# A change to a kernel

A Trainium2 kernel in raw Bass. Each change is traced through the code before it is run; then its result is given, and at the end why.

## The inputs

From the reference program:

~~~python
D_MODEL = 1024
BATCH = 1
SEQ = 512
DEPTH = 2
DEC_BATCH = 8
DEC_SEQ = 1
PAST_LEN = 2048
PAGE_SIZE = 128
PLE_DIM = 256
N_MIXERS = 2
N_A = (DEPTH + 1) // 2
N_B = DEPTH // 2
EPS = 1e-6
ML_HEADS = 4
ML_DV = D_MODEL // ML_HEADS
ML_DK = ML_DV // 2
ML_CHUNK = 64
ML_HK = ML_HEADS * ML_DK
ML_IN = 2 * ML_HK + 2 * D_MODEL + 2 * ML_HEADS
FORGET_BIAS = 3.0
SW_HEADS = 16
SW_KV_HEADS = 4
SW_HD = D_MODEL // SW_HEADS
SW_GROUP = SW_HEADS // SW_KV_HEADS
WINDOW = 128
SW_BLOCK = WINDOW
SW_IN = (SW_HEADS + 2 * SW_KV_HEADS) * SW_HD
ROPE_THETA = 10000.0
D_FF = 2816
CONV_W = 3
kernel_name = "hybrid_mlstm_swa_convffn_decode_step"
_drawn_inputs = setup_inputs
def setup_inputs(seed: int = 0) -> dict:
    key = jax.random.key(seed)
    ks = iter(jax.random.split(key, 32))
    def nrm(shape, scale=1.0):
        return jax.random.normal(next(ks), shape, jnp.float32) * scale
    nbuf = min(WINDOW, PAST_LEN)
    D = D_MODEL
    return {
        "x_prompt": nrm((BATCH, SEQ, D)),
        "x_sample": nrm((DEC_BATCH, DEC_SEQ, D)),
        "p_prompt": nrm((DEPTH, BATCH, SEQ, PLE_DIM)),
        "p_sample": nrm((DEPTH, DEC_BATCH, DEC_SEQ, PLE_DIM)),
        "state_mlstm_C": nrm((N_A, DEC_BATCH, ML_HEADS, ML_DK, ML_DV)),
        "state_mlstm_n": nrm((N_A, DEC_BATCH, ML_HEADS, ML_DK)),
        "state_mlstm_m": nrm((N_A, DEC_BATCH, ML_HEADS)),
        "cache_swa_k": nrm((N_B, DEC_BATCH, nbuf, SW_KV_HEADS, SW_HD)),
        "cache_swa_v": nrm((N_B, DEC_BATCH, nbuf, SW_KV_HEADS, SW_HD)),
        "state_conv": nrm((DEPTH, DEC_BATCH, CONV_W - 1, 2 * D_FF)),
        "g_pre_mix": 1.0 + nrm((DEPTH, D), 0.02),
        "g_post_mix": 1.0 + nrm((DEPTH, D), 0.02),
        "g_pre_ffn": 1.0 + nrm((DEPTH, D), 0.02),
        "g_post_ffn": 1.0 + nrm((DEPTH, D), 0.02),
        "g_ple": 1.0 + nrm((DEPTH, D), 0.02),
        "ml_w_in": nrm((N_A, D, ML_IN), D ** -0.5),
        "ml_b_gate": nrm((N_A, 2 * ML_HEADS), 0.1) + jnp.repeat(jnp.array([0.0, FORGET_BIAS], jnp.float32), ML_HEADS),
        "ml_w_out": nrm((N_A, D, D), D ** -0.5),
        "sw_w_in": nrm((N_B, D, SW_IN), D ** -0.5),
        "sw_sinks": nrm((N_B, SW_HEADS), 0.5),
        "sw_w_out": nrm((N_B, SW_HEADS * SW_HD, D), (SW_HEADS * SW_HD) ** -0.5),
        "ffn_w_up": nrm((DEPTH, D, 2 * D_FF), D ** -0.5),
        "ffn_conv_w": nrm((DEPTH, CONV_W, 2 * D_FF), CONV_W ** -0.5),
        "ffn_conv_b": nrm((DEPTH, 2 * D_FF), 0.02),
        "ffn_w_down": nrm((DEPTH, D_FF, D), D_FF ** -0.5),
        "ple_w_proj": nrm((DEPTH, PLE_DIM, D), PLE_DIM ** -0.5),
        "ple_w_gate": nrm((DEPTH, D, D), D ** -0.5),
    }
def setup_inputs(seed=0):
    import zlib
    import numpy as np
    out = dict(_drawn_inputs(seed))
    spreads = {}
    factors = {'g_post_ffn': 3.377, 'g_ple': 200.0, 'sw_sinks': 8.0}
    for name, (base, spread) in spreads.items():
        noise = np.random.default_rng([zlib.crc32(name.encode()), seed]).standard_normal(out[name].shape)
        drawn = base * np.exp(spread * noise) if base else spread * noise
        out[name] = __import__('jax').numpy.asarray(drawn.astype(out[name].dtype))
    for name, factor in factors.items():
        out[name] = (out[name] * factor).astype(out[name].dtype)
    return out
~~~

## The kernel

This version passes the check below. Parts that the changes do not touch are left out, as marked.

~~~python
from contextlib import ExitStack
import concourse.bass as bass
from concourse import mybir
F32 = mybir.dt.float32
F32R = mybir.dt.float32r
BF16 = mybir.dt.bfloat16
ALU = mybir.AluOpType
ACT = mybir.ActivationFunctionType
AXX = mybir.AxisListType.X
P = 128
D = 1024
KT = D // P
# ... lines 13 to 18 stand in the diff
DK_SCALE = float(P) ** -0.5
NB = SEQ // P
HD = 64
# ... lines 22 to 24 left out
PAST, WINDOW, THETA = 2048, 128, 10000.0
FT = 22
UP = 2 * FT
DKH = FT // 2
EKT = 2
# ... lines 30 to 36 left out
SPLIT = 3
STAGES = [("kv", 12, KT), ("qo", 12, KT), ("mout", KT, KT),
# ... lines 39 to 41 left out
ORDER = [name for name, _, _ in STAGES]
COUNT = {name: n for name, n, _ in STAGES}
DEPTHK = {name: k for name, _, k in STAGES}
CHUNK0, SLOT, USED, BEFORE = {}, {}, {}, {}
# ... lines 46 to 48 left out
LASTQ = COUNT["qkv"] - 1
# ... lines 50 to 52 left out
PIECES = (slice(0, HT), slice(HT, HT + HT // 2), slice(HT + HT // 2, T))
# ... lines 54 to 56 left out
for _s in ORDER:
    CHUNK0[_s] = _c
    for _k in range(COUNT[_s]):
# ... lines 60 to 63 left out
        elif _s[:2] == "up" and SPLIT <= _k < 2 * SPLIT:
            _slot = NRING + _k - SPLIT
        elif _s[:3] == "ple" and 1 <= _k <= NEXTRA:
            _slot = NRING + _k - 1
        else:
            _slot, _ring = _ring, (_ring + 1) % NRING
        SLOT[_c], BEFORE[_c] = _slot, _last.get(_slot)
# ... lines 71 to 76 stand in the diff
    READ0[_s], YREAD0[_s], ACC0[_s], MA0[_s] = _r, _y, _a, _m
    if _s in ("mout", "sout"):
        _y, _a, _m = _y + 2 * KT, _a + 2 * KT, _m + KT
    elif _s[:4] == "down":
# ... lines 81 to 97 left out
GROUPED = {sq: n + 1 for n, sq in enumerate(sq for sq in PREROOT if sq[0][:2] != "up" or sq[1])}
POST = {"up0": "mout", "ple0": "down0", "up1": "sout", "ple1": "down1"}
G_PRE_MIX, G_POST_MIX, G_PRE_FFN, G_POST_FFN, G_PLE = range(5)
C_IDENT, C_ONES, C_CAUSAL, C_BAND = 0, P, 2 * P, 3 * P
C_SEL = 5 * P
C_THREE = C_SEL + NH * P
C_EYE = C_THREE + DEC
C_ALL = C_EYE + DEC * DEC
SSTEP = 40
# ... lines 107 to 109 left out
        self.eng, self.sem, self.n = eng, sem, 0
# ... lines 111 to 116 left out
def build(nc, g):
    with ExitStack() as ctx:
        def at(name, shape, offset, dt=F32):
            return nc.alloc_sbuf_tensor_at(name, shape, dt, offset=offset)
# ... lines 121 to 133 left out
        def sem(name):
            return ctx.enter_context(nc.semaphore(name))
        def psum(name, shape):
            return ctx.enter_context(nc.psum_tensor(name, shape, F32))
# ... lines 138 to 146 stand in the diff
            wH.append(region(f"wH{i}", [P, blocks[i] * P], F32R))
            where = region.top
            wL.append(region(f"wL{i}", [P, blocks[i] * P], F32R))
            raw.append(at(f"raw{i}", [P, blocks[i] * P], where))
# ... lines 151 to 156 left out
        sq = sb("sq", [P, 2, T])
        acc = sb("acc", [P, T])
        rstd = sb("rstd", [P, T])
# ... lines 160 to 165 left out
        const = sb("const", [P, C_ALL])
# ... lines 167 to 169 left out
        sst = sb("sst", [P, 8])
        ident = const[:, C_IDENT:C_IDENT + P]
        ones = const[:, C_ONES:C_ONES + P]
        causal = const[:, C_CAUSAL:C_CAUSAL + P]
        band = const[:, C_BAND:C_BAND + 2 * P]
# ... lines 175 to 200 stand in the diff
        pwo = em("pwo", [P, KT, T])
# ... lines 202 to 204 left out
        y_ml = at("y_ml", [P, KT, T], ml.top)
# ... lines 206 to 214 left out
        ml.top = prob_end
# ... lines 216 to 280 left out
        sp = u[:, 0, 2:3 + WINDOW]
# ... lines 282 to 291 left out
        s_x_mid, s_const_rest = sem("x_middle_in"), sem("const_rest_in")
# ... lines 293 to 300 left out
        s_mm, s_read = sem("chunk_done"), sem("tile_read")
# ... lines 302 to 304 left out
        s_yr, s_dve, s_act = sem("y_read"), sem("dve_step"), sem("act_step")
# ... lines 306 to 311 left out
        s_c1, s_update, s_added = sem("conv_second"), sem("update_ready"), sem("update_added")
# ... lines 313 to 318 stand in the diff
        s_rows0, s_cols, s_dml, s_wcol = sem("gate_rows_zero"), sem("cols_ready"), sem("col_shift"), sem("wcol_ready")
# ... lines 320 to 338 left out
        s_vt, s_vtr, s_qp, s_sps, s_sz, s_se = (sem("v_turned"), sem("v_turn_read"), sem("qpad_ready"),
                                               sem("sample_scores"), sem("sample_shift"), sem("sample_exp"))
# ... lines 341 to 349 left out
        def tokens(q):
            return slice(q * HT, (q + 1) * HT)
        def ahead(stage, k):
            while k >= COUNT[stage]:
                stage, k = ORDER[ORDER.index(stage) + 1], k - COUNT[stage]
# ... lines 355 to 360 stand in the diff
            if stage[:2] == "up":
                return side if c == 2 else tile[c % 2 if c < SPLIT else (c + 1) % 2]
            if stage[:4] == "down":
                return tile[(c + 1) % 2]
            if stage[:3] == "ple":
                return side if c == 2 else tile[(c + 1) % 2 if c < SPLIT else c % 2]
            if stage == "kv":
                return (tile[0], tile[1], side, sums)[c] if c < SPLIT + 1 else tile[c % 2]
            if stage == "qkv" and c == 0:
                return side
            return tile[c % 2]
# ... lines 372 to 377 left out
        def p_bank(j):
            return (side, tile[0])[j % 2]
# ... lines 380 to 410 left out
        HALF = KT // 2 * P
        first_weights, front_in = [g.weights["kv"][c, :, 0:HALF] for c in range(2)], g.front
        @block.sync
        def _(sp):
# ... lines 415 to 422 left out
            def load(stage, k):
# ... lines 424 to 431 left out
                if stage == "mout" and k == NRING + 2:
                    sp.wait_ge(s_num, NB * NH)
                if stage == "mout" and k == NRING + 3:
                    sp.wait_ge(s_cps, 16)
                if stage == "mout" and k == NRING + 4:
                    sp.wait_ge(s_afin, NH + 1)
                    sp.wait_ge(s_out, 16 * 2)
                if stage[:3] == "ple" and k == 1:
                    sp.wait_ge(s_mm, CHUNK0["pw" + stage[3]])
                if stage == "sout" and k == NRING:
                    sp.wait_ge(s_pv, 4 * NB)
                    sp.wait_ge(s_out, 16 * STORED_L0)
                if stage == "sout" and k == KT - 1:
                    sp.wait_ge(s_spw, 1)
                sp.dma_start(raw[SLOT[c]][:, 0:DEPTHK[stage] * P], g.weights[stage][k]).then_inc(s_raw[SLOT[c]], 16)
            for stage in ORDER:
                for k in range(2 if stage == "kv" else 0, COUNT[stage]):
# ... lines 449 to 455 stand in the diff
            for i, piece in enumerate(PIECES):
                sp.wait_ge(s_h, 2 * KT + i)
                sp.dma_start(g.y[:, KT - 1, piece], h[:, KT - 1, piece]).then_inc(s_ystored, 16)
            sp.wait_ge(s_ystored, 16 * 6)
        def update(k):
# ... lines 461 to 467 stand in the diff
            made.did(nc.gpsimd.memset(maskedB[0:HD, :], NEG))
# ... lines 469 to 481 left out
            pool.wait_ge(s_mm, CHUNK0["qkv"] + 2)
# ... lines 483 to 522 left out
        def _(pool):
# ... lines 524 to 600 left out
            for layer in range(NL):
                up, down, ple = f"up{layer}", f"down{layer}", f"ple{layer}"
                if layer:
                    pool.wait_ge(s_hid, FT)
# ... lines 605 to 609 left out
                if layer == 0:
                    for i, (r0, r1) in enumerate(COPIES):
                        pool.wait_ge(s_mm, CHUNK0["up0"] + 4 * i + 4)
                        pool.dma_start(g.v_s[r0:r1], g.vc_in[r0 + 1:r1 + 1]).then_inc(s_out, 16)
                    pool.wait_ge(s_mm, CHUNK0["up0"] + 4 * len(COPIES) + 4)
                    pool.dma_start(g.conv_old, g.conv_prev[:, :, :, 1, :]).then_inc(s_out, 16)
                    stored += len(COPIES) + 1
                pool.wait_ge(s_hid, FT * (layer + 1))
                pool.dma_start(g.newrows[layer], newrows[:]).then_inc(s_out, 16)
# ... lines 619 to 624 stand in the diff
                        pool.dma_start(dst, src).then_inc(s_swc, 16)
                    band_and_sinks(pool)
# ... lines 627 to 630 left out
                    pool.wait_ge(s_vtr, 3)
# ... lines 632 to 637 stand in the diff
                    stored += 4
# ... lines 639 to 641 left out
        def _(act):
            chain = Chain(act, s_act)
            def high(stage, k):
# ... lines 645 to 647 left out
                nc.scalar.activation(wH[j][:, 0:n], raw[j][:, 0:n], ACT.Copy).then_inc(s_high, 1)
# ... lines 649 to 651 left out
            def root(stage, q, dst):
                act.wait_ge(s_ss, SUM[stage, q])
                nc.scalar.activation(dst[:, tokens(q)], sums[:, q, 0:HT], ACT.Sqrt, bias=eps[:, 0:1],
                                     scale=1.0 / D).then_inc(s_root, 1)
            def pre_root(stage, q):
                act.wait_ge(s_squ, KT + PREROOT[stage, q])
                nc.scalar.activation(rstd[:, tokens(q)], sums[:, q, 0:HT], ACT.Sqrt, bias=eps[:, 0:1],
                                     scale=1.0 / (32 * D if (stage, q) in GROUPED else D)).then_inc(s_rootp, 1)
            def group_sums(stage, q):
                act.wait_ge(s_psum, GROUPED[stage, q])
                nc.scalar.activation(square(stage, q, 0), sums[:, q, 0:HT], ACT.Copy).then_inc(s_psumr, 1)
            def inputs(stage, k, q, layer, norm):
                act.wait_ge(s_added, ADD0[POST[stage]] + KT * q + k + 1)
# ... lines 665 to 670 stand in the diff
                        act.wait_ge(s_ma, MA0[stage] + 1)
                    else:
                        act.wait_ge(s_mm, CHUNK0[stage] + COUNT[stage])
                    src, k, acc0 = bank(stage, c)[:, q, 0:HT], c, ACC0[stage] + 1
                else:
                    if q == 0:
                        act.wait_ge(s_ma, MA0[stage] + c + 1)
                    else:
                        act.wait_ge(s_mm, CHUNK0[stage] + c + 1)
                    src, k, acc0 = unit_bank(stage, c, q), c, ACC0[stage] + 1 + KT * q
# ... lines 681 to 683 left out
                nc.scalar.activation(sq[:, k % 2, tokens(q)], src, ACT.Square).then_inc(s_yr, 1)
            def first_high(c, half):
                act.wait_ge(s_raw[c] if half else s_raw0[c], 16)
                part = slice(half * HALF, (half + 1) * HALF)
# ... lines 688 to 693 left out
            for k in range(KT):
# ... lines 695 to 706 left out
                nc.scalar.activation(xH[:, k, :], h[:, k, :], ACT.Copy,
                                     scale=gains[:, 0, G_PRE_MIX, k:k + 1]).then_inc(s_xh, 1)
            for k in range(SQA):
                nc.scalar.activation(squares[:, k, :], h[:, k, :], ACT.Square).then_inc(s_sq, 1)
            high("kv", 2)
            act.wait_ge(s_part, 1)
            nc.scalar.activation(gpart[:], sums[:, 0, 0:HT], ACT.Copy).then_inc(s_gpart, 1)
            high("kv", 3)
            act.wait_ge(s_squ, KT)
            nc.scalar.activation(halves(rstd[:]), sums[:, :, 0:HT], ACT.Sqrt, bias=eps[:, 0:1],
                                 scale=1.0 / D).then_inc(s_root, 1)
            for c in range(COUNT["kv"]):
                if c == 0:
                    high("kv", 4)
                    act.wait_ge(s_nabs, 1)
                    chain.link(nc.scalar.activation(u[0:NH, 1, 0:T], u[0:NH, 1, 0:T], ACT.Exp))
# ... lines 723 to 728 stand in the diff
                    nc.scalar.activation(erow, brow[:], ACT.Exp, scale=-1.0).then_inc(s_rexp, 1)
# ... lines 730 to 732 left out
            def outer_product(b):
# ... lines 734 to 736 left out
                for n in range(NH):
                    row = vbc[:, b % 2, n * DV:(n + 1) * DV]
                    last = nc.scalar.activation(row, row, ACT.Copy, scale=ntmp[:, 0, n, b:b + 1])
                last.then_inc(s_outer, 1)
            def decays(n):
# ... lines 742 to 748 left out
                for j in range(NB):
                    block = slice(j * P, j * P + P)
                    last = nc.scalar.activation(prob[:, n % 2, block], cg[:, block], ACT.Exp, bias=acol[:, j, n:n + 1])
                last.then_inc(s_expd, 1)
            def numerators(n):
                for b in range(NB):
                    if b % 2 == 0:
                        act.wait_ge(s_den, 2 * n + b // 2 + 1)
                    nc.scalar.activation(ytok[n % 2][:, b, :], num_bank(b)[:, 0:DV], ACT.Copy,
                                         scale=rden[:, NB * (n % 2) + b:NB * (n % 2) + b + 1]).then_inc(s_nr, 1)
            def sigmoids(k0, k1):
                act.wait_ge(s_read, READ0["qo"] + NH + k1)
                nc.scalar.activation(kvq[:, NH + k0:NH + k1, :], kvq[:, NH + k0:NH + k1, :], ACT.Sigmoid).then_inc(s_sigo, 1)
            def x_high(n):
                act.wait_ge(s_afin, n + 2)
                for k in (2 * n, 2 * n + 1):
                    nc.scalar.activation(xH[:, k, :], o_tile(k), ACT.Copy).then_inc(s_xh, 1)
            for c in range(COUNT["qo"]):
# ... lines 767 to 771 left out
                if c == 9:
# ... lines 773 to 778 stand in the diff
                numerators(n)
# ... lines 780 to 785 left out
            def feed_forward(layer, mixer, y, beside):
                up, down, pw, ple = f"up{layer}", f"down{layer}", f"pw{layer}", f"ple{layer}"
# ... lines 788 to 826 left out
                def hid_high(p):
                    act.wait_ge(s_gated, FT * layer + p + 1)
                    nc.scalar.activation(touch[:], eps[:], ACT.Copy)
                    nc.scalar.activation(hidH[:, p, :], cv[:], ACT.Copy).then_inc(s_hh, 1)
                for c in range(UP):
                    if c > SPLIT:
                        high(*ahead(up, c + 2))
                    r, dst = c % 2, (cg, cv)[c % 2]
                    if r:
                        act.wait_ge(s_cc, UP * layer + c)
                        nc.scalar.activation(cg[:], cg[:], ACT.Silu).then_inc(s_silu, 1)
                        if c > 1:
# ... lines 839 to 844 stand in the diff
                hid_high(FT - 1)
                for c in range(COUNT[down] - 2):
                    high(down, c + 2)
                    if c == 4:
                        act.wait_ge(s_p, 16 * (layer + 1))
# ... lines 850 to 861 stand in the diff
                    for q in range(2):
                        if j % 4 == 3 and q == 1:
                            act.wait_ge(s_mm, CHUNK0[pw] + j // 4 + 1)
                        else:
                            act.wait_ge(s_pw, 2 * (KT - 1) * layer + 2 * j + q + 1 - j // 4)
                        nc.scalar.activation(pwo[:, j, tokens(q)], p_bank(j)[:, q, 0:HT], ACT.Copy).then_inc(s_pwr, 1)
# ... lines 868 to 903 left out
                pre_root(ple, 1)
# ... lines 905 to 910 stand in the diff
                    for i, piece in enumerate(PIECES):
                        act.wait_ge(s_read, READ0[ple] + KT + i)
                        nc.scalar.activation(sg[3][:, piece], sg[3][:, piece], ACT.Sigmoid).then_inc(s_sig, 1)
                def next_high(c):
                    if layer + 1 < NL:
                        act.wait_ge(s_h, KT * layer + c + 1)
                        nc.scalar.activation(pxH[:, c, :], h[:, c, :], ACT.Copy,
                                             scale=gains[:, layer + 1, G_PRE_MIX, c:c + 1]).then_inc(s_xh, 1)
                        if c >= 2:
                            act.wait_ge(s_acc, ACC0["qkv"] + c)
                        nc.scalar.activation(sq[:, c % 2, :], h[:, c, :], ACT.Square).then_inc(s_psq, 1)
# ... lines 922 to 939 left out
            def rotate(t):
                act.wait_ge(s_read, READ0["qkv"] + t + 1)
                if t > 3:
                    act.wait_ge(s_rotr, t - 3)
                for i in range(3):
                    rotate_part(t, i)
                rotate_part(t, 3).then_inc(s_rot, 1)
# ... lines 947 to 950 left out
            def exps(gi):
# ... lines 952 to 956 left out
                for c in range(4):
                    last = nc.scalar.activation(
# ... lines 959 to 980 left out
            def x_high_samples(c):
                if c == 5:
                    act.wait_ge(s_satt, 1)
                    nc.scalar.activation(xH[:, :, SEQ:T], att[:, :, SEQ:T], ACT.Copy).then_inc(s_xh, 1)
            for c in range(COUNT["qkv"]):
# ... lines 986 to 989 left out
                    exps(g)
# ... lines 991 to 1002 stand in the diff
                if gi + 1 < groups:
# ... lines 1004 to 1010 left out
            sample_exps()
# ... lines 1012 to 1031 stand in the diff
                c = CHUNK0[stage] + k0
                weights_ready(c)
                out = bank(stage, k0)
# ... lines 1035 to 1041 stand in the diff
            def free_after(stage, k0):
                r = READ0[stage]
                if stage == "kv":
                    if k0 == SPLIT:
                        pe.wait_ge(s_gread, 1)
                    else:
                        pe.wait_ge(s_read, r + (k0 - 3 if k0 < SPLIT + 3 else k0 - 1))
                elif stage[:2] == "up" or stage[:3] == "ple":
                    pe.wait_ge(s_read, r + (k0 - 2 if k0 < SPLIT + 2 else k0 - 1))
                elif r + k0 >= 2:
                    pe.wait_ge(s_read, r + k0 - 1)
            def square_group(stage, q, part):
                pe.wait_ge(s_sq, SQ0[stage] + KT * q + 4 * part + 4)
# ... lines 1055 to 1068 left out
            def y_sum(stage, q):
# ... lines 1070 to 1076 left out
                mm = nc.tensor.matmul(sums[:, q, 0:HT], ones, acc[:, tokens(q)], start=True, stop=whole)
                if whole:
                    mm.then_inc(s_ss, 1)
                    return
# ... lines 1081 to 1087 stand in the diff
                    mm = nc.tensor.matmul(sums[32 * j:32 * j + 32, 0, 0:HT], wg[:, k, :], h[:, k, tokens(q)],
                                          start=(k < 2), stop=(k >= KT - 2), skip_group_check=True)
# ... lines 1090 to 1092 left out
                    nc.tensor.matmul(bank("kv", c)[:, q, 0:HT], w[SLOT[c]][:, k * P:k * P + P], xpart[:, k, tokens(q)],
                                     start=start, stop=False)
            def first_tiles():
# ... lines 1096 to 1115 left out
                for k in range(2):
                    first_product(1, k, wH, xL)
                pe.wait_ge(s_low0, 2)
                for k in range(2):
                    first_product(1, k, wL, xH)
            def first_chunk(c, k0, k1):
# ... lines 1122 to 1128 stand in the diff
            for _ in range(6):
                nc.tensor.matmul(side[:, 1, 0:HT], spin[:, HT:HT + P], spin[:, 0:HT], start=True, stop=True)
# ... lines 1131 to 1159 left out
            def memory_query(b):
                pe.wait_ge(s_cnew, b + 1)
                for n in range(NH):
                    mm = nc.tensor.matmul(sums[32 * n:32 * n + DEC, 1, 0:DV], qmask[:, b % 2, n, :],
                                          cring[:, b % 2, n, :], start=b == 0, stop=b == DEC - 1,
                                          skip_group_check=True)
# ... lines 1166 to 1307 left out
            def feed_forward(layer, mixer, beside):
                up, down, pw, ple = f"up{layer}", f"down{layer}", f"pw{layer}", f"ple{layer}"
                mixer_units(mixer, 0, beside)
                def between(c, k):
# ... lines 1312 to 1328 left out
                for c in range(SPLIT):
                    second_half(up, c, 5, KT)
# ... lines 1331 to 1337 stand in the diff
                        if k0 == 0:
                            pe.wait_ge(s_hid, FT * layer + (part + 1) * DKH)
                        weights_ready(c)
                        if part == 0:
                            if k0 < 2:
                                pe.wait_ge(s_read, READ0[up] + UP - 1 + k0)
# ... lines 1344 to 1351 stand in the diff
                    out = bank(down, KT - 1)[:, q, 0:HT]
                    for part in range(2):
                        c = d0 + 2 * (KT - 1) + part
# ... lines 1355 to 1361 left out
                        if q == 1:
                            mm.then_inc(s_mm, 1)
# ... lines 1364 to 1366 left out
                for j in range(KT):
                    c, jj = CHUNK0[pw] + j // 4, j % 4
                    if jj == 0:
                        weights_ready(c)
                    for q in range(2):
# ... lines 1372 to 1378 stand in the diff
                    if j == 5:
                        square_group(ple, 0, 0)
                        square_group(ple, 0, 1)
                yd = YREAD0[down]
# ... lines 1383 to 1414 left out
            def window_scores(gi):
# ... lines 1416 to 1426 left out
                for e in range(2):
                    for half in range(2):
                        r = slice(HD * half, HD * half + HD)
                        m = 2 * n + e
                        k0 = max(HD * m - P, 0)
                        at0 = 1 if e == 0 and n > 0 else 0
                        nc.tensor.matmul(banks[half][:, e, at0 + 2 * HD - HD * m + k0:at0 + 3 * HD], queries[r, gp, m * P:m * P + P],
                                         qk[r, gp // 2, k0:HD * m + HD], start=e == 0, stop=False,
                                         skip_group_check=True)
# ... lines 1436 to 1521 left out
            def first_chunks():
# ... lines 1523 to 1529 stand in the diff
                tiles(0, 0, 7)
                free_after("qkv", 1)
                weights_ready(CHUNK0["qkv"] + 1)
# ... lines 1533 to 1542 left out
            for c in range(2, COUNT["qkv"]):
                g = c - FIRST
                def attend(k):
# ... lines 1546 to 1551 left out
                    if c == LASTQ and k == KT - 4:
                        window_scores(BESIDE)
                    if c == LASTQ and k == KT - 3:
                        turn(BESIDE - 1)
                if c > 2:
# ... lines 1557 to 1563 stand in the diff
            window_scores(BESIDE + 1)
            for gi in range(BESIDE, groups):
# ... lines 1566 to 1589 left out
        def _(dve):
# ... lines 1591 to 1615 left out
            def residual(post, pre, y, layer, g_post, g_pre):
                def step(k, q):
                    n = ADD0[post] + KT * q
                    if k < KT:
                        if n + k >= 2:
                            dve.wait_ge(s_added, n + k - 1)
                        nc.vector.scalar_tensor_tensor(
                            out=update(k), in0=y[:, k, tokens(q)], scalar=gains[:, layer, g_post, k:k + 1],
                            in1=cg[:, tokens(q)], op0=ALU.mult, op1=ALU.mult).then_inc(s_update, 1)
                    if 1 <= k <= KT:
                        dve.wait_ge(s_update, n + k)
                        nc.vector.tensor_tensor(h[:, k - 1, tokens(q)], h[:, k - 1, tokens(q)], update(k - 1), ALU.add
                                                ).then_inc(s_added, 1)
# ... lines 1629 to 1638 stand in the diff
                dve.wait_ge(s_ma, MA0[stage] + c + 1)
                nc.vector.tensor_tensor(dst[:, tokens(0)], bank(stage, c)[:, 0, 0:HT], rstd[:, tokens(0)], ALU.mult)
            def second_read(stage, c, dst):
                dve.wait_ge(s_mm, CHUNK0[stage] + c + 1)
                nc.vector.tensor_tensor(dst[:, tokens(1)], bank(stage, c)[:, 1, 0:HT], rstd[:, tokens(1)], ALU.mult
                                        ).then_inc(s_read, 1)
                dve.wait_ge(s_read, READ0[stage] + c + 1)
            def add_unit(stage, c, q):
                dve.wait_ge(s_yr, YREAD0[stage] + KT * q + c + 1)
# ... lines 1648 to 1650 left out
            def clear_acc():
                nc.vector.memset(acc[:], 0.0).then_inc(s_acc, 1)
            def first_low(c, half):
                dve.wait_ge(s_high if half else s_high0, c + 1)
                part = slice(half * HALF, (half + 1) * HALF)
# ... lines 1656 to 1839 left out
            def gated(n):
                dve.wait_ge(s_numt, n + 1)
                for half in range(2):
                    o = kvq[:, NH + 2 * n + half, 0:SEQ]
                    last = nc.vector.tensor_tensor(o, side[:, half, :], o, ALU.mult)
                last.then_inc(s_afin, 1)
            def o_low(n):
# ... lines 1847 to 1853 stand in the diff
                    nc.vector.tensor_copy(stok[:], sums[0:STOK, 1, 0:DV]).then_inc(s_stok, 1)
                scaled_read("qo", c, kvq[:, c + 3 * NH if c < NH else c, :], scale=DK_SCALE if c < NH else 1.0)
                if c < COUNT["qo"] - 1:
                    low(*ahead("qo", c + 2))
# ... lines 1858 to 1914 left out
            def feed_forward(layer, mixer, y, beside):
# ... lines 1916 to 1966 left out
                def conv(c):
                    r, dst = c % 2, (cg, cv)[c % 2]
# ... lines 1969 to 1997 left out
                for c in range(COUNT[down] - 2):
                    low(down, c + 2)
                    if c == 4:
                        dve.wait_ge(s_ph, layer + 1)
# ... lines 2002 to 2007 stand in the diff
                low(pw, 0)
                dve.wait_ge(s_yr, YREAD0[down] + KT)
                dve.wait_ge(s_acc, ACC0[down] + KT)
                nc.vector.tensor_tensor(acc[:, tokens(0)], acc[:, tokens(0)], sq[:, (KT - 1) % 2, tokens(0)], ALU.add
# ... lines 2012 to 2035 left out
                last = layer + 1 == NL
# ... lines 2037 to 2058 left out
                def last_chunk():
                    n, c = KT * (layer + 1), KT - 1
                    def read(i):
                        piece, q = PIECES[i], int(i > 0)
# ... lines 2063 to 2295 left out
    wide = np.concatenate([w, np.zeros((w.shape[0], 1), w.dtype)], axis=1)
# ... lines 2297 to 2331 left out
    kv = seq(hk, NH) + seq(2 * hk, KT)
    qo = seq(0, NH) + seq(2 * hk + D, KT)
    order = [(2 * G + half) * NG + j for G in range(2) for j in range(NG) for half in range(2)]
    qcols = np.concatenate([hd * HD + np.arange(HD) for hd in order])
    qkv = seq((NQ + NKV) * HD, 2) + seq(NQ * HD, 2) + list(qcols.reshape(KT, P))
# ... lines 2337 to 2400 left out
    rows = o["newrows"].reshape(NL, P, FT, 2, 2 + DEC).transpose(0, 4, 3, 2, 1).reshape(NL, 2 + DEC, UP * P)
# ... lines 2402 to 2413 left out
~~~

## The check

Each version is built for the chip and then run in the instruction-level simulator with its race detector on. The run must end, and the outputs must be finite and agree with the reference within bounds. A version can fail by a data race, a semaphore race, a deadlock, NaN or inf, wrong values, a read of memory that it has not written, or a refusal by the build. The simulator fills memory that was never written with NaN and refuses most reads of bytes that still belong to an earlier tile.

## Change 1, to the kernel above

~~~diff
--- before.py
+++ after.py
@@ -13,6 +13,7 @@
 SEQ, DEC = 512, 8
 T = SEQ + DEC
 HT = T // 2
+WIDE = 256
 NL = 2
 EPS = 1e-6
 NH, DV = 4, 256
@@ -71,6 +72,19 @@
         _uses[_slot] = USED[_c] = _uses.get(_slot, 0) + 1
         _last[_slot] = _c
         _c += 1
+def wide(stage, c):
+    if stage[:2] == "up":
+        return c >= SPLIT
+    if stage[:4] == "down":
+        return c < KT - 1
+    if stage[:3] == "ple":
+        return SPLIT <= c < KT - 1
+    return stage == "kv" and c >= 2 or stage in ("qo", "qkv") and c < COUNT[stage] - 1
+JOIN = {}
+for _s in ORDER:
+    for _k in range(KT if _s[:4] == "down" else COUNT[_s]):
+        if wide(_s, _k):
+            JOIN[_s, _k] = len(JOIN)
 READ0, YREAD0, ACC0, SUM, MA0 = {}, {}, {}, {}, {}
 _r = _y = _a = _n = _m = 0
 for _s in ORDER:
@@ -138,9 +152,9 @@
         sb = Region((nc.sbuf_base + 31) // 32 * 32)
         h = sb("h", [P, KT, T])
         xH_at = sb.top
-        xH = sb("xH", [P, KT, T], F32R)
-        xL_at = sb.top
-        xL = sb("xL", [P, KT, T], F32R)
+        xHL = sb("xHL", [P, 2, KT, T], F32R)
+        xH, xL = xHL[:, 0], xHL[:, 1]
+        xL_at = xH_at + KT * T * 4
         blocks = [KMAX] * NRING + [KT] * NEXTRA
         wH, wL, raw = [], [], []
         def weight_slot(i, region):
@@ -175,26 +189,28 @@
         sel = const[0:NH, C_SEL:C_SEL + NH * P].rearrange("k (h m) -> k h m", h=NH)
         three = const[:, C_THREE:C_THREE + DEC]
         eye = const[:, C_EYE:C_EYE + DEC * DEC]
+        apart_early = const[:, C_BAND:C_BAND + WIDE]
         low_at = sb.top
         gate_more = at("gate_more", [P, 2, T], sb.top)
         sg = [u[:, r, 2:2 + T] for r in range(2)] + [gate_more[:, r, :] for r in range(2)]
-        pH = sb("pH", [P, EKT, T], F32R)
-        pin_at = sb.top
-        pL = sb("pL", [P, EKT, T], F32R)
+        pin_at = sb.top + EKT * T * 4
+        pHL = sb("pHL", [P, 2, EKT, T], F32R)
+        pH, pL = pHL[:, 0], pHL[:, 1]
         pin = at("pin", [P, EKT, T], pin_at)
+        apart_late = at("apart_late", [P, WIDE], pin_at)
         arena = sb.top
         y_down = at("y_down", [P, KT, T], xL_at)
         ff = Region(arena)
-        hidH = ff("hidH", [P, FT, T], F32R)
-        hidL = ff("hidL", [P, FT, T], F32R)
+        hidHL = ff("hidHL", [P, 2, FT, T], F32R)
+        hidH, hidL = hidHL[:, 0], hidHL[:, 1]
         extra = Region((nc.sbuf_usable_end - NEXTRA * 2 * KT * P * 4) // 32 * 32)
         assert extra.top >= arena + (FT + SPLIT) * T * 4
         extra_at = extra.top
         for i in range(NRING, NRING + NEXTRA):
             weight_slot(i, extra)
         em = Region(arena)
-        pxH = em("pxH", [P, KT, T], F32R)
-        pxL = em("pxL", [P, KT, T], F32R)
+        pxHL = em("pxHL", [P, 2, KT, T], F32R)
+        pxH, pxL = pxHL[:, 0], pxHL[:, 1]
         after_px = em.top
         squares_up = [at(f"squares_up{i}", [P, 2 * KT, HT], start) for i, start in enumerate((arena, after_px - KT * T * 4))]
         squares_ple = at("squares_ple", [P, 3 * KT // 2, HT], arena)
@@ -313,6 +329,8 @@
         s_pad, s_p, s_ph, s_pr = sem("pad_zero"), sem("p_in"), sem("p_high"), sem("p_ready")
         s_sig, s_side = sem("sigmoid_done"), sem("side_read")
         s_psq = sem("ple_square")
+        s_apart, s_joined = sem("high_results_copied"), sem("results_joined")
+        s_band = sem("band_in")
         s_out, s_ystored = sem("stored"), sem("y_stored")
         s_st, s_nabs, s_ln, s_rows, s_rexp = (sem("state_in"), sem("gate_abs"), sem("gate_ln"),
                                               sem("rows_ready"), sem("rows_exp"))
@@ -355,6 +373,16 @@
             return stage, k
         def depth(c):
             return next(DEPTHK[s] for s in reversed(ORDER) if CHUNK0[s] <= c)
+        def apart(stage):
+            if stage == "qkv":
+                return acc[:, 0:WIDE]
+            return apart_late[:] if stage[:3] == "ple" else apart_early
+        def results(stage, c):
+            if wide(stage, c):
+                return bank(stage, c)[:].rearrange("p q t -> p (q t)")[:, WIDE:WIDE + T]
+            return bank(stage, c)[:, :, 0:HT]
+        def as_results(stage, c, ap):
+            return ap if wide(stage, c) else halves(ap)
         def halves(ap):
             return ap.rearrange("p (q t) -> p q t", q=2)
         def bank(stage, c):
@@ -449,7 +477,8 @@
                     load(stage, k)
                     if stage == "kv" and k == 2:
                         sp.dma_start(const[:, 0:C_CAUSAL], g.const[:, 0:C_CAUSAL]).then_inc(s_const, 16)
-                        sp.dma_start(const[:, C_CAUSAL:], g.const[:, C_CAUSAL:]).then_inc(s_const_rest, 16)
+                        for piece in (slice(C_CAUSAL, C_BAND), slice(C_SEL, C_ALL)):
+                            sp.dma_start(const[:, piece], g.const[:, piece]).then_inc(s_const_rest, 16)
             for k0, k1 in ((0, 4), (4, 6), (6, 7)):
                 sp.wait_ge(s_h, KT + k1)
                 sp.dma_start(g.y[:, k0:k1, :], h[:, k0:k1, :]).then_inc(s_ystored, 16)
@@ -461,7 +490,7 @@
             return cv[:, k % 2 * HT:(k % 2 + 1) * HT]
         def band_and_sinks(pool):
             made = Chain(pool, s_made)
-            pool.wait_ge(s_const_rest, 16)
+            pool.wait_ge(s_band, 16)
             made.did(nc.gpsimd.memset(bandB[:], 0.0))
             made.did(nc.gpsimd.memset(maskedB[:], 0.0))
             made.link(nc.gpsimd.tensor_copy(spreadB[:], band[:, 0:P]))
@@ -619,6 +648,8 @@
                 stored += 1
                 pool.dma_start(pin[:], g.p[layer]).then_inc(s_p, 16)
                 if layer == 0:
+                    pool.wait_ge(s_joined, JOIN["down0", KT - 2] + 1)
+                    pool.dma_start(band, g.const[:, C_BAND:C_SEL]).then_inc(s_band, 16)
                     pool.wait_ge(s_mm, CHUNK0["ple0"] + 1 + NEXTRA)
                     nc.gpsimd.memset(qpad[:], 0.0).then_inc(s_qz, 1)
                     for dst, src in ((sinks[:], g.sinks), (cos_t[:], g.cos_t), (sin_t[:], g.sin_t)):
@@ -632,6 +663,7 @@
                     pool.dma_start(g.v_s[WINDOW - 1], vnew[:]).then_inc(s_out, 16)
                     last_rotation(pool)
                     pool.wait_ge(s_ss, SUM["qkv", 0])
+                    pool.wait_ge(s_joined, JOIN["qkv", LASTQ - 1] + 1)
                     nc.gpsimd.memset(acc[:], 0.0).then_inc(s_acc, 1)
                     pool.wait_ge(s_rope, 2 + KT)
                     nc.gpsimd.memset(spad, 0.0).then_inc(s_spz, 1)
@@ -665,6 +697,13 @@
                 nc.scalar.activation(xH[:, k, tokens(q)], h[:, k, tokens(q)], ACT.Copy,
                                      scale=gains[:, layer, norm, k:k + 1]).then_inc(s_xh, 1)
                 nc.scalar.activation(square(stage, q, k), h[:, k, tokens(q)], ACT.Square).then_inc(s_sq, 1)
+            def set_apart(stage, c):
+                if wide(stage, c):
+                    j = JOIN[stage, c]
+                    act.wait_ge(s_mm, CHUNK0[stage] + (2 * c + 2 if stage[:4] == "down" else c + 1))
+                    if j:
+                        act.wait_ge(s_joined, j)
+                    nc.scalar.activation(apart(stage), bank(stage, c)[:, 0, 0:WIDE], ACT.Copy).then_inc(s_apart, 1)
             def y_unit(stage, y, c, q):
                 if stage[:4] == "down":
                     if q == 0:
@@ -723,6 +762,7 @@
                     nc.scalar.activation(u[0:NH, 1, 0:T], u[0:NH, 1, 0:T], ACT.Ln, bias=1.0).then_inc(s_ln, 1)
                 if c >= 3:
                     high(*ahead("kv", c + 2))
+                set_apart("kv", c)
                 if c == 4:
                     act.wait_ge(s_rows, 1)
                     nc.scalar.activation(srow[:], srow[:], ACT.Exp).then_inc(s_rexp, 1)
@@ -773,6 +813,7 @@
                     sigmoids(0, 4)
                 if c == 11:
                     sigmoids(4, 7)
+                set_apart("qo", c)
             sigmoids(7, KT)
             high("mout", 2)
             for n in range(NH):
@@ -839,6 +880,7 @@
                             act.wait_ge(s_hid, FT * layer + c // 2)
                     elif c:
                         hid_high(c // 2 - 1)
+                    set_apart(up, c)
                     act.wait_ge(s_read, READ0[up] + c + 1)
                     nc.scalar.activation(dst[:], u[:, r, 2:], ACT.Identity, bias=taps[:, r, 3:4],
                                          scale=taps[:, r, 2:3]).then_inc(s_ca, 1)
@@ -850,12 +892,13 @@
                         nc.scalar.activation(pH[:], pin[:], ACT.Copy).then_inc(s_ph, 1)
                     if c % 2:
                         k = c // 2
-                        act.wait_ge(s_mm, CHUNK0[down] + c + 1)
-                        src = bank(down, k)[:, :, 0:HT]
-                        nc.scalar.activation(halves(y_down[:, k, :]), src, ACT.Copy)
+                        set_apart(down, k)
+                        act.wait_ge(s_joined, JOIN[down, k] + 1)
+                        src = results(down, k)
+                        nc.scalar.activation(y_down[:, k, :], src, ACT.Copy)
                         if k >= 2:
                             act.wait_ge(s_acc, ACC0[down] + k)
-                        nc.scalar.activation(halves(sq[:, k % 2, :]), src, ACT.Square).then_inc(s_yr, 1)
+                        nc.scalar.activation(sq[:, k % 2, :], src, ACT.Square).then_inc(s_yr, 1)
                 high(pw, 0)
                 load_sqrt()
                 def p_copy(j):
@@ -905,6 +948,7 @@
                 for c in range(5, KT):
                     high(ple, c)
                 def sigmoid(c):
+                    set_apart(ple, c)
                     act.wait_ge(s_read, READ0[ple] + c + 1)
                     nc.scalar.activation(sg[c % 4], sg[c % 4], ACT.Sigmoid).then_inc(s_sig, 1)
                 def last_sigmoid():
@@ -991,12 +1035,13 @@
                 if g > 0:
                     att_high(g - 1)
                 high(*ahead("qkv", c + 2))
-                if 2 <= c < LASTQ:
-                    rotate(c)
                 if c == 0:
                     act.wait_ge(s_ss, SUM["qkv", 0])
                     nc.scalar.activation(halves(rstd[:]), sums[:, :, 0:HT], ACT.Sqrt, bias=eps[:, 0:1],
                                          scale=1.0 / D).then_inc(s_root, 1)
+                set_apart("qkv", c)
+                if 2 <= c < LASTQ:
+                    rotate(c)
             exps(BESIDE)
             att_high(BESIDE - 1)
             for gi in range(BESIDE, groups):
@@ -1012,20 +1057,28 @@
             feed_forward(1, "sout", y_sw, x_high_samples)
         @block.tensor
         def _(pe):
+            def wide_product(c, w, x, k, out, first, last):
+                wh, wl = (t[SLOT[c]][:, w * P:w * P + P] for t in (wH, wL))
+                right = out[:, 1, 0:T - WIDE]
+                nc.tensor.matmul(out[:, 0, :], wh, x[:, :, k, 0:WIDE], start=first, stop=last, skip_group_check=True)
+                nc.tensor.matmul(right, wh, x[:, 0, k, WIDE:T], start=first, stop=False)
+                nc.tensor.matmul(right, wh, x[:, 1, k, WIDE:T], start=False, stop=False)
+                nc.tensor.matmul(out[:, 0, WIDE:2 * WIDE], wl, x[:, 0, k, 0:WIDE], start=False, stop=last, skip_group_check=True)
+                return nc.tensor.matmul(right, wl, x[:, 0, k, WIDE:T], start=False, stop=last)
             def product(c, w, x, k, out, first, last):
                 wh, wl = (t[SLOT[c]][:, w * P:w * P + P] for t in (wH, wL))
                 for q in range(2):
-                    nc.tensor.matmul(out[:, q, 0:HT], wh, x[0][:, k, tokens(q)], start=first, stop=False)
+                    nc.tensor.matmul(out[:, q, 0:HT], wh, x[:, 0, k, tokens(q)], start=first, stop=False)
                 for q in range(2):
-                    nc.tensor.matmul(out[:, q, 0:HT], wh, x[1][:, k, tokens(q)], start=False, stop=False)
+                    nc.tensor.matmul(out[:, q, 0:HT], wh, x[:, 1, k, tokens(q)], start=False, stop=False)
                 for q in range(2):
-                    mm = nc.tensor.matmul(out[:, q, 0:HT], wl, x[0][:, k, tokens(q)], start=False, stop=last)
+                    mm = nc.tensor.matmul(out[:, q, 0:HT], wl, x[:, 0, k, tokens(q)], start=False, stop=last)
                 return mm
             def half_product(c, w, x, k, q, out, first, last):
                 wh, wl = (t[SLOT[c]][:, w * P:w * P + P] for t in (wH, wL))
-                nc.tensor.matmul(out, wh, x[0][:, k, tokens(q)], start=first, stop=False)
-                nc.tensor.matmul(out, wh, x[1][:, k, tokens(q)], start=False, stop=False)
-                return nc.tensor.matmul(out, wl, x[0][:, k, tokens(q)], start=False, stop=last)
+                nc.tensor.matmul(out, wh, x[:, 0, k, tokens(q)], start=first, stop=False)
+                nc.tensor.matmul(out, wh, x[:, 1, k, tokens(q)], start=False, stop=False)
+                return nc.tensor.matmul(out, wl, x[:, 0, k, tokens(q)], start=False, stop=last)
             def weights_ready(c):
                 pe.wait_ge(s_low, c + 1)
             def chunk(stage, k0, x, fresh=False, between=lambda k: None):
@@ -1035,7 +1088,7 @@
                 for k in range(KT):
                     if fresh:
                         pe.wait_ge(s_xr, XSET[stage] + k + 1)
-                    mm = product(c, k, x, k, out, k == 0, k == KT - 1)
+                    mm = (wide_product if wide(stage, k0) else product)(c, k, x, k, out, k == 0, k == KT - 1)
                     if k < KT - 1:
                         between(k)
                 mm.then_inc(s_mm, 1)
@@ -1081,7 +1134,7 @@
                 pe.wait_ge(s_yr, YREAD0[stage] + (KT * (q + 1) if stage[:4] != "down" else KT + q))
                 nc.tensor.matmul(sums[:, q, 0:HT], ones, sq[:, (KT - 1) % 2, tokens(q)], start=False, stop=True
                                  ).then_inc(s_ss, 1)
-            X = (xH, xL)
+            X = xHL
             def gate_parts(k):
                 for q in range(2):
                     j = 2 * (k % 2) + q
@@ -1122,7 +1175,7 @@
                 for k in range(k0, k1):
                     if c == 0:
                         pe.wait_ge(s_xr, k + 1)
-                    mm = product(c, k, X, k, bank("kv", c), k == 0, k == KT - 1)
+                    mm = (wide_product if wide("kv", c) else product)(c, k, X, k, bank("kv", c), k == 0, k == KT - 1)
                 if k1 == KT:
                     mm.then_inc(s_mm, 1)
             pe.wait_ge(s_spin, 2)
@@ -1331,7 +1384,7 @@
                 for c in range(SPLIT, UP):
                     free_after(up, c)
                     chunk(up, c, X)
-                d0, hid = CHUNK0[down], (hidH, hidL)
+                d0, hid = CHUNK0[down], hidHL
                 for k0 in range(KT - 1):
                     for part in range(2):
                         c = d0 + 2 * k0 + part
@@ -1344,8 +1397,8 @@
                             else:
                                 pe.wait_ge(s_yr, YREAD0[down] + k0 - 1)
                         for k in range(DKH):
-                            mm = product(c, k, hid, part * DKH + k, bank(down, k0), k == 0 and part == 0,
-                                         k == DKH - 1 and part == 1)
+                            mm = wide_product(c, k, hid, part * DKH + k, bank(down, k0), k == 0 and part == 0,
+                                              k == DKH - 1 and part == 1)
                         mm.then_inc(s_mm, 1)
                 pe.wait_ge(s_yr, YREAD0[down] + KT - 2)
                 for q in range(2):
@@ -1372,7 +1425,7 @@
                         if j >= 2:
                             pe.wait_ge(s_pwr, 2 * KT * layer + 2 * (j - 2) + q + 1)
                         for k in range(EKT):
-                            mm = half_product(c, EKT * jj + k, (pH, pL), k, q, p_bank(j)[:, q, 0:HT], k == 0, k == EKT - 1)
+                            mm = half_product(c, EKT * jj + k, pHL, k, q, p_bank(j)[:, q, 0:HT], k == 0, k == EKT - 1)
                         mm.then_inc(s_mm if jj == 3 and q == 1 else s_pw, 1)
                     if j == 0:
                         y_sum(down, 1)
@@ -1523,7 +1576,7 @@
                 def tiles(c, k0, k1):
                     for k in range(k0, k1):
                         pe.wait_ge(s_xr, XSET["qkv"] + k + 1)
-                        mm = product(CHUNK0["qkv"] + c, k, (pxH, pxL), k, bank("qkv", c), k == 0, k == KT - 1)
+                        mm = (wide_product if wide("qkv", c) else product)(CHUNK0["qkv"] + c, k, pxHL, k, bank("qkv", c), k == 0, k == KT - 1)
                     if k1 == KT:
                         mm.then_inc(s_mm, 1)
                 weights_ready(CHUNK0["qkv"])
@@ -1557,7 +1610,7 @@
                     free_after("qkv", c)
                 if g > 0:
                     pe.wait_ge(s_soft, g)
-                chunk("qkv", c, (pxH, pxL), between=attend)
+                chunk("qkv", c, pxHL, between=attend)
                 if c == 2:
                     turn_values()
             weigh(BESIDE - 1)
@@ -1629,10 +1682,18 @@
                     if k >= 2:
                         x_low(pre, k - 2, q, layer, g_pre)
                 return step
-            def scaled_read(stage, c, dst, rows=P, scale=1.0):
+            def join(stage, c):
+                if wide(stage, c):
+                    j, low_results = JOIN[stage, c], bank(stage, c)[:, 0, WIDE:2 * WIDE]
+                    dve.wait_ge(s_apart, j + 1)
+                    nc.vector.tensor_tensor(low_results, low_results, apart(stage), ALU.add).then_inc(s_joined, 1)
+            def scaled_read(stage, c, dst, scale=1.0):
+                join(stage, c)
                 dve.wait_ge(s_mm, CHUNK0[stage] + c + 1)
-                nc.vector.scalar_tensor_tensor(out=halves(dst), in0=bank(stage, c)[0:rows, :, 0:HT], scalar=scale,
-                                               in1=halves(rstd[0:rows, :]), op0=ALU.mult, op1=ALU.mult
+                if wide(stage, c):
+                    dve.wait_ge(s_joined, JOIN[stage, c] + 1)
+                nc.vector.scalar_tensor_tensor(out=as_results(stage, c, dst), in0=results(stage, c), scalar=scale,
+                                               in1=as_results(stage, c, rstd[:]), op0=ALU.mult, op1=ALU.mult
                                                ).then_inc(s_read, 1)
                 dve.wait_ge(s_read, READ0[stage] + c + 1)
             def first_read(stage, c, dst):
@@ -1847,7 +1908,7 @@
                 for k in (2 * n, 2 * n + 1):
                     dve.wait_ge(s_xh, XSET["mout"] + k + 1)
                     gated_low(nc.vector, k)
-            dve.wait_ge(s_const_rest, 16)
+            dve.wait_ge(s_const_rest, 32)
             for c in range(COUNT["qo"]):
                 if c == COUNT["qo"] - 1:
                     dve.wait_ge(s_snum, DEC)
@@ -2002,6 +2063,7 @@
                         nc.vector.tensor_tensor(pL[:], pin[:], pH[:].bitcast(F32), ALU.subtract).then_inc(s_pr, 1)
                     if c % 2:
                         k = c // 2
+                        join(down, k)
                         dve.wait_ge(s_yr, YREAD0[down] + k + 1)
                         dve.wait_ge(s_acc, ACC0[down] + k + 1)
                         nc.vector.tensor_tensor(acc[:], acc[:], sq[:, k % 2, :], ALU.add).then_inc(s_acc, 1)
~~~

### Trace

1. The hunks in order.
- `WIDE = 256`.
- `wide(stage, c)` and the numbering `JOIN`.
- `xH`/`xL` become views of `xHL`.
- `apart_early` is const columns C_BAND..C_BAND+256. `pH`/`pL` become `pHL`, and `apart_late` lies at `pin_at`. `hidHL` and `pxHL` are built the same way.
- Semaphores `s_apart`, `s_joined`, `s_band`.
- Helpers `apart`, `results`, `as_results`.
- The const load skips the band: two DMAs on `s_const_rest`.
- Pool: `band_and_sinks` waits `s_band`, the band DMA moves to the end of down0, and the `acc` memset also waits `s_joined`.
- ACT: `set_apart` in kv, qo, up, down, ple and qkv. Down reads the joined result. In qkv, `rotate` moves after the root.
- PE: `wide_product`, with x given as one four-dimensional AP.
- DVE: `join`, `scaled_read` without `rows`, the wait of 32, and a join in down.

2. Layout. The old sizes per partition are: xH 8*520*4 = 16640 = 520*32, pH 2*520*4 = 4160 = 130*32, hidH 22*520*4 = 45760 = 1430*32. All are multiples of 32, so merging each pair moves no address. `xL_at = xH_at + KT*T*4` and `pin_at = sb.top + 4160` are the old places of xL and pL. `gate_more` (2*520*4 = 4160) covers exactly pH, so it ends where `apart_late` begins. There is no growth.

3. Arithmetic of `wide_product`. `out[:, 0, :]` has 512 columns. The moving operand `x[:, :, k, 0:256]` is 2*256 = 512, the limit for one bank. Columns 0..255 receive wh*xH, and 256..511 receive wh*xL. The wl*xH product adds to 256..511. `right` is bank 1, columns 0..263, tokens 256..519, and takes all three products. The join adds the copied columns 0..255 into 256..511. `results` is flat 256..775: 256 columns of bank 0, then 264 of bank 1, which are tokens 0..519 in order. The sum is complete.

4. Do the start flags lose anything? At k=0 the first matmul covers the whole of bank 0 with start, which clears the bits and writes everything. The Trainium skill's PSUM page says a later matmul without the flag adds where the bit is set, so wl*xH accumulates. Bank 1 starts once, by its own first matmul, and each start clears only its own bank. In down, part 1 has `k == 0 and part == 0` false, so it accumulates on. At the last k the stop on the full-bank matmul precedes the wl one. Both carry `skip_group_check=True`, and `last_mm` has no effect of its own.

5. Operands. `join` reads one PSUM tensor and one SBUF tensor and writes fp32 PSUM: legal on DVE. `results` crosses a bank boundary in one DVE or ACT read, and the skill's advanced-details page allows one instruction to read several banks. The step from H to L is at most 22*520 = 11440 elements, inside 16 bits. Matmul outputs stay within a bank.

6. Is L ready when the first matmul now reads H and L together? The kv chunks 0 and 1, which use `first_product` on partial inputs, are not wide. `tiles` waits `XSET["qkv"] + k + 1` before both versions of the product, and down waits `s_hid` per part. The old product read L two matmuls later with no wait between, so no wait was bypassed.

7. JOIN order. SPLIT=3, KT=8. kv 2..11 gives 0..9, qo 0..10 gives 10..20, and up0 3..43 gives 21..61. down0 0..6 gives 62..68, ple0 3..6 gives 69..72, then qkv. ACT for kv 2: `s_mm` >= 3, j=0, copy, `s_apart`=1. DVE: `s_apart` >= 1, add, `s_joined`=1. kv 3: ACT waits `s_joined` >= 1 before overwriting the apart buffer. Both semaphores have one incrementing engine and strict alternation, so no wait is met by another increment. Down's k=6 waits `s_mm` at CHUNK0+14, both parts. Its loop runs c to 13, so k=0..6 matches the wide set.

8. Bank conflicts. DVE touches the bank only after `s_apart`, hence after PE and the ACT read. In down, ACT's read follows `s_joined`. PE reuses a bank after `s_read`, or `s_yr` in down, both later than the join. Same-engine DVE read after write has `dve.wait_ge(s_joined, JOIN[stage, c] + 1)`. Closed.

9. `apart_early`. ACT writes the band columns from kv 2 on. From C_CAUSAL on, the sync queue now loads only C_CAUSAL..C_BAND and C_SEL..C_ALL, so none of its DMAs overlaps. The band DMA waits `s_joined` >= 69, the last down0 join, the last reader. ple uses `apart_late` and qkv uses `acc`, so the band stays intact until up1, after attention has consumed its copies. The two const DMAs total 32, and DVE waits the full 32. Pool no longer waits on that semaphore, but its `s_joined` wait comes after DVE passed 32.

10. `apart_late`. First written after `s_mm` of ple chunk 3, past all pw matmuls that read pL. The layer-1 `pin` DMA waits `s_hid` of layer 1, well after ple0's joins. `acc` in qkv: ACT writes it only after waiting `s_ss` at SUM["qkv", 0], so the ones matmul has read it. Pool's memset waits the last qkv join. Putting `set_apart` after the root is what makes this safe.

11. Can ACT wait on DVE work that stands behind the join?
- kv: chunk 4's `set_apart` stands before the `s_rows` wait.
- qo: `sigmoids(4, 7)` at c=11 needs `s_read` 11, chunk 10, set apart one trip earlier.
- down: DVE's join(k) follows acc(k-1), and ACT's `s_acc` wait for k comes later. No cycle.
- up: at c=5 ACT waits `s_cc` >= 5 before `set_apart`. This needs DVE to finish conv 4 before it blocks in the read of 5. At even c, `hid_high` waits `s_gated` in the same way. The order of `conv` and `scaled_read` on DVE is left out, so this stays open.
- ple and qkv: `set_apart(ple, c)` stands first in `sigmoid`. In qkv, `att_high(g - 1)` stands before `set_apart`. Its weighing runs inside chunk c, ahead of that chunk's end, but DVE's order is left out there too.

12. Which chunks are read through `scaled_read`? qo visibly is. For kv, up, ple and qkv the calls are left out. The dropped `rows` argument would matter only to a hidden caller. Nothing printed contradicts the change.

13. Weighing. Sums, flags, aliases, counts and bank ordering close on printed lines. The riskiest new access is the reuse of one apart buffer across chunks, closed by `act.wait_ge(s_joined, j)`. The only open danger is a cycle in the up loop or in qkv through the unseen DVE order, and no printed line forms one. The forecast is a pass, with deadlock as the main alternative.

Verdict before the run: it passes the check (chance of passing: 73 in 100).

### Result

The version passed the check. It also gave the right result on a Trainium2 chip.

## Why change 1 passed

A near version failed with a data race:

~~~text
RaceCondition: Single-core race (core 0)
WRITE(apart_late_79) without proper synchronization with prior op WRITE(vst_135) which is DVE instruction #916, but this WRITE is only synchronized with DVE instructions through #914.
Prior Instruction I-14764 : DVE TensorCopy wait:S[v_turned]>=1 out=[dt.float32@vst_135_set:[[1024, 128], [256, 4], [1, 128]]] in=[dt.float32@side_set:[[1024, 128], [1, 512]]]  update:S[v_turn_read]++1
Current Instruction I-1906 : ACT Activation wait:S[results_joined]>=76 out=[dt.float32@apart_late_79_set:[[256, 128], [1, 256]]] in=[dt.float32@tile1_set:[[1024, 128], [1, 256]], 0, 1, 0] func=ActivationFunctionType.Copy  update:S[high_results_copied]++1
~~~

From that version to this one:

~~~diff
--- before.py
+++ after.py
@@ -375,5 +375,7 @@
             return next(DEPTHK[s] for s in reversed(ORDER) if CHUNK0[s] <= c)
         def apart(stage):
-            return apart_late[:] if stage[:3] == "ple" or stage == "qkv" else apart_early
+            if stage == "qkv":
+                return acc[:, 0:WIDE]
+            return apart_late[:] if stage[:3] == "ple" else apart_early
         def results(stage, c):
             if wide(stage, c):
@@ -662,4 +664,5 @@
                     last_rotation(pool)
                     pool.wait_ge(s_ss, SUM["qkv", 0])
+                    pool.wait_ge(s_joined, JOIN["qkv", LASTQ - 1] + 1)
                     nc.gpsimd.memset(acc[:], 0.0).then_inc(s_acc, 1)
                     pool.wait_ge(s_rope, 2 + KT)
~~~

The weak place is where qkv's 256 set-apart columns live. `apart_late` lies at `pin_at`, and during qkv its bytes serve other tensors too. Here `apart` returns `acc[:, 0:WIDE]` for qkv.

Three lines keep that buffer clean:
- ACT passes `act.wait_ge(s_ss, SUM["qkv", 0])` at c = 0, before its first `set_apart("qkv", c)`, so the squares' sum has been read.
- `act.wait_ge(s_joined, j)` holds each overwrite until the previous join has read the buffer.
- Pool waits `JOIN["qkv", LASTQ - 1] + 1` before its `memset(acc[:], 0.0)`.

The near version sent qkv to `apart_late[:]`. Its message has ACT waiting `results_joined` >= 76. Counting JOIN, qkv starts at 73, so this is chunk 3. That wait asks for chunk 2's join, and `rotate(2)` before it waits for chunk 2's `s_read`; by the message, all of this orders ACT only behind DVE #914. The DVE copy #916, which follows the value turn issued after chunk 2, writes `vst` on overlapping bytes, and nothing orders the two. The deciding rule comes from the message: a wait covers DVE work only up to the instruction that made the increment. The placement of `vst` is not printed; the overlap is the message's.

The trace in hindsight. The forecast was right. Step 10 decided it: it found the `s_ss` wait and the root placed first, which protect `acc`, and Pool's new join wait. It did not ask why qkv leaves `apart_late`, so the `vst` overlap was missed. Step 13 named reuse of the buffer across chunks as the riskiest access; the near run kept that same wait and still raced.

Recounted: 10 + 11 + 41 + 7 + 4 entries put qkv at 73, which fits the message's 76 for chunk 3.

Steps 11 and 12 rested on left-out DVE order and left-out `scaled_read` callers. The pass settles both: no cycle in up or qkv, and no broken caller.

To carry over. When a scratch buffer is shared by stages through aliased memory, list for each stage every other tensor live on those bytes and check that the writer waits for that tensor's accesses. A wait on the buffer's own reader covers the other engine only up to that increment.
